# A change to a kernel

A Trainium2 kernel in raw Bass. Each change is traced through the code before it is run; then its result is given, and at the end why.

## The inputs

From the reference program:

~~~python
D_MODEL = 1024
BATCH = 1
SEQ = 2048
DEPTH = 1
DEC_BATCH = 1
DEC_SEQ = 32
PAST_LEN = 4096
CHUNK = 64
Q_BLOCK = 2 * CHUNK
HEAD_DIM = 64
D_R = D_MODEL // 2
D_F = D_MODEL - D_R
D_MIX = D_R + D_F
RWKV_HEADS = D_R // HEAD_DIM
FOX_HEADS = D_F // HEAD_DIM
DECAY_LORA = 64
A_LORA = 64
G_LORA = 128
RWKV_COLS = 3 * D_R + DECAY_LORA + A_LORA + G_LORA
FOX_COLS = 3 * D_F + FOX_HEADS + D_F
IN_COLS = RWKV_COLS + FOX_COLS
SHIFT = 2
N_EXPERTS = 32
N_GROUPS = 4
EXPERTS_PER_GROUP = N_EXPERTS // N_GROUPS
TOP_K = 2
D_EXPERT = D_MODEL // 2
MOE_BLOCK = 128
ALPHA = (2 * DEPTH) ** 0.25
BETA = (8 * DEPTH) ** -0.25
FORGET_BIAS = 3.0
LN_EPS = 1e-5
GN_EPS = 64e-5
QK_EPS = 1e-6
SCALE = HEAD_DIM ** -0.5
kernel_name = 'hybrid_rwkv7_fox_grouped_moe_stream_step'
~~~

The reference program's inputs, by name, type and shape:

~~~text
x_prompt: float32 [1, 2048, 1024]
x_sample: float32 [1, 32, 1024]
cache_fox_k: float32 [1, 1, 4096, 8, 64]
cache_fox_v: float32 [1, 1, 4096, 8, 64]
cache_fox_logf: float32 [1, 1, 4096, 8]
state_rwkv: float32 [1, 1, 8, 64, 64]
state_rwkv_shift: float32 [1, 1, 1, 1792]
w_in: float32 [1, 1024, 3848]
rwkv_mu: float32 [1, 1792]
rwkv_w0: float32 [1, 512]
rwkv_w2: float32 [1, 64, 512]
rwkv_a0: float32 [1, 512]
rwkv_a2: float32 [1, 64, 512]
rwkv_g2: float32 [1, 128, 512]
rwkv_k_k: float32 [1, 512]
rwkv_k_a: float32 [1, 512]
rwkv_r_k: float32 [1, 8, 64]
rwkv_lnx_w: float32 [1, 512]
rwkv_lnx_b: float32 [1, 512]
fox_b_f: float32 [1, 8]
fox_q_g: float32 [1, 64]
fox_k_g: float32 [1, 64]
w_out: float32 [1, 1024, 1024]
ln1_g: float32 [1, 1024]
ln1_b: float32 [1, 1024]
ln2_g: float32 [1, 1024]
ln2_b: float32 [1, 1024]
router_w: float32 [1024, 32]
router_b: float32 [32]
moe_w1: float32 [1, 32, 1024, 512]
moe_w3: float32 [1, 32, 1024, 512]
moe_w2: float32 [1, 32, 512, 1024]
~~~

## The kernel

This version passes the check below. Parts that the changes do not touch are left out, as marked.

~~~python
from contextlib import ExitStack
import concourse.bass as bass
from concourse import mybir
F32 = mybir.dt.float32
I32 = mybir.dt.int32
U32 = mybir.dt.uint32
ALU = mybir.AluOpType
ACT = mybir.ActivationFunctionType
AX_X = mybir.AxisListType.X
P = 128
D = 1024
KD = D // P
SEQ = 2048
NEW = 32
PAST = 4096
NT = SEQ // P
# ... lines 17 to 19 left out
DH = 64
DG = HEADS * DH
PAIRS = HEADS // 2
# ... lines 23 to 42 left out
    def __init__(self, sem, names, ahead=1):
        self.sem, self.names, self.ahead, self.at = sem, names, ahead, 0
        assert len(set(names)) == len(names)
    def begin(self, eng):
        eng.nop().then_inc(self.sem, self.ahead * len(self.names))
    def done(self, name):
        assert self.names[self.at % len(self.names)] == name, (self.names[self.at % len(self.names)], name)
        self.at += 1
        return self.sem, 1
    def after(self, name, t):
        return self.sem, (t + self.ahead) * len(self.names) + self.names.index(name) + 1
def hold(eng, sem):
    eng.sem_inc(sem, 1)
def begin_stores(eng, stored, per_tile=16):
# ... lines 57 to 64 left out
    keep = {}
    def sb(name, shape, dt=F32):
        keep[name] = ctx.enter_context(nc.sbuf_tensor(name, shape, dt))
        return keep[name]
    ready = ctx.enter_context(nc.semaphore("constants_ready"))
    keep["constants_ready"] = ready
    ident, ones, upto, before, after = (sb(n, [P, P]) for n in ("ident", "ones", "upto", "before", "after"))
    halves, causal = sb("halves", [P, P]), sb("causal", [P, P])
# ... lines 73 to 75 left out
    sb("logits", [P, TILES, EXPERTS])
# ... lines 77 to 79 left out
    sb("row", [P, TILES, 2], I32)
# ... lines 81 to 118 left out
def fox_projection(nc, io, keep):
    with ExitStack() as ctx:
        def sb(name, shape, dt=F32):
            return ctx.enter_context(nc.sbuf_tensor(name, shape, dt))
        def sem(name):
            return ctx.enter_context(nc.semaphore(name))
        psum = [ctx.enter_context(nc.psum_tensor(f"fp{b}", [P, 512], F32)) for b in range(8)]
        X, Q, K, V, G, S, T = psum[0:2], psum[2], psum[3], psum[4], psum[5], psum[6], psum[7]
# ... lines 127 to 142 left out
        negc = sb("f_negc", [P, HEADS])
        qT = sb("f_qT", [P, 2, DG])
        kT = sb("f_kT", [P, 2, DG])
        cT = sb("f_cT", [HEADS, 2, P])
# ... lines 147 to 161 left out
        block = ctx.enter_context(nc.Block())
# ... lines 163 to 206 left out
        def _(pool):
            pool.wait_ge(*xpe.after("xT1", NT - 2))
            pool.memset(x[:, 0, :], 0.0).then_inc(pool_ready, 1)
# ... lines 210 to 293 left out
        def _(eng):
# ... lines 295 to 300 left out
            def tile(t, slot, j):
# ... lines 302 to 329 left out
                eng.reciprocal(ss[:, 2, :], ss[:, 1, :]).then_inc(*dve.done("rs"))
                eng.wait_ge(*dve.after("rs", t))
                eng.wait_ge(*pe.after("qT", t - 1))
                for n, (name, out, g) in enumerate((("q", qn[:, :], qg), ("k", kn[:, slot, :], kg))):
                    heads = out.rearrange("p (h d) -> p h d", d=DH)
# ... lines 335 to 340 left out
                eng.wait_ge(*pe.after("cT", t))
                eng.tensor_copy(cT[:, slot, :], S[0:HEADS, 128:128 + P]).then_inc(*dve.done("cT"))
                eng.wait_ge(*pe.after("kT", t))
                eng.tensor_copy(kT[:, slot, :], T[:, :]).then_inc(*dve.done("kT"))
            with eng.Fori(0, NT // 2) as j:
                for slot in (0, 1):
                    tile(2 * j + slot, slot, j)
            eng.wait_ge(*dve.after("carry", NT - 1))
            eng.memset(carry[:, :], 0.0).then_inc(carry_zeroed, 1)
            eng.wait_ge(carry_zeroed, 3)
            tile(NT, 0, NT // 2)
# ... lines 352 to 362 stand in the diff
        g2 = sb("r_g2", [P, DG])
        mu = sb("r_mu", [P, RCH])
        par = sb("r_par", [P, 7, PAIRS])
        one_ka = sb("r_one_ka", [P, PAIRS])
        x = sb("r_x", [P, 2, D])
        xT = sb("r_xT", [P, KD, P])
        pr = sb("r_pr", [P, RCH, P + 1])
        last = sb("r_last", [P, RCH])
# ... lines 371 to 373 left out
        def quad(name):
# ... lines 375 to 406 left out
        cleared = sem("r_cleared")
# ... lines 408 to 439 left out
        def emptied(uses, engines, step, t):
            i = [u[0] for u in uses].index(step)
            found = []
            for b in uses[i][1]:
                before = [u for u in uses[:i] if b in u[1]]
                u = before[-1] if before else [u for u in uses if b in u[1]][-1]
                found.append(engines[u[2][0]].after(u[2][1], t if before else t - 1))
            return found
# ... lines 448 to 451 left out
        def eight(tile, at=0):
# ... lines 453 to 462 left out
        block = ctx.enter_context(nc.Block())
# ... lines 464 to 632 left out
            def turn(u, name, bank, src, made):
                eng.wait_ge(*made)
                pre_free(name, u)
                for p in range(PAIRS):
                    mm = eng.transpose(pre_bank(bank)[:, p * P:(p + 1) * P], src[:, p, :], ident)
                mm.then_inc(*pre.done(name))
# ... lines 639 to 991 left out
        def _(eng):
# ... lines 993 to 999 left out
            eng.tensor_tensor(eye[:, :], keep["ident"][:, 0:C], keep["ident"][:, C:P], ALU.add).then_inc(eye_made, 1)
            for c in (0, 1):
                h = half_of(c)
                eng.tensor_copy(earlier[h, 0, :], keep["before"][h, h])
                eng.tensor_copy(earlier[h, 1, :], keep["upto"][h, h])
                eng.tensor_copy(later[h, :], keep["after"][h, h])
# ... lines 1006 to 1056 left out
                put(pdve, "nmax", u, eng.tensor_scalar(nrm[:, :, :], nrm[:, :, :], 1e-12, None, ALU.max))
# ... lines 1058 to 1082 left out
            def values(u):
                shift(u, "v", pre.after("vT", u - 1))
# ... lines 1085 to 1094 left out
            def masked(u):
# ... lines 1096 to 1099 left out
                def row(m, n=C):
# ... lines 1101 to 1156 left out
            def rest(t, s, j, *names):
# ... lines 1158 to 1183 left out
            def tile(t, slot, j, first=False, following=True):
                u, s = t + 1, 1 - slot
                def before(*names):
# ... lines 1187 to 1223 left out
                if following:
                    received(u, s)
                    masked(u)
# ... lines 1227 to 1229 left out
                    eng.wait_ge(state_pe, 2)
                    eng.tensor_copy(st[:, :, :], PA[:, 1, 0:PAIRS * DH].rearrange("p (a v) -> p a v", a=PAIRS))\
                       .then_inc(state_dve, 1)
            run(eng, prepare, tile)
            rest(NT, 0, NT // 2, "yc", "ysq", "var", "rstd", "y1", "y2", "y3", "y4", "out")
# ... lines 1235 to 1453 stand in the diff
    HG = HEADS // 2
    with ExitStack() as ctx:
        def sb(name, shape, dt=F32):
            return ctx.enter_context(nc.sbuf_tensor(name, shape, dt))
        def sem(name):
            return ctx.enter_context(nc.semaphore(name))
        bank = [ctx.enter_context(nc.psum_tensor(f"sp{b}", [P, 512], F32)) for b in range(8)]
# ... lines 1461 to 1463 left out
        negc = sb("c_negc", [HEADS, NEW])
# ... lines 1465 to 1471 left out
        kT = sb("c_kT", [P, 2, DG])
        v = sb("c_v", [P, CT + 1, DG])
        logit = sb("c_logit", [P, 2, KEYS])
        nmax = sb("c_nmax", [P, 2])
        total = sb("c_total", [P, 2])
        inv = sb("c_inv", [P, 2])
        pn = sb("c_pn", [P, 2, 2, P])
        pT = sb("c_pT", [P, 2, 2, P])
# ... lines 1480 to 1482 left out
        v_loaded = sem("c_v_loaded")
        made = sem("c_made")
        ready = sem("c_ready")
# ... lines 1486 to 1490 left out
        turned = (bank[3], bank[7])
        final_pe = sem("c_final_pe")
        soft = sem("c_soft")
        exped = sem("c_exped")
# ... lines 1495 to 1499 left out
        block = ctx.enter_context(nc.Block())
# ... lines 1501 to 1503 left out
        def _(sp):
# ... lines 1505 to 1513 left out
            with sp.Fori(0, CT // 2) as j:
                for s in (0, 1):
                    row = sp.snap(j * (-2 * P) + (CT - 1 - s) * P)
# ... lines 1517 to 1536 left out
        def _(eng):
# ... lines 1538 to 1541 left out
            ident = keep["ident"][:, :]
# ... lines 1543 to 1555 left out
            def turn(n, s, turn_no):
                eng.wait_ge(k_loaded[s], 16 * (turn_no + 1))
                if not (isinstance(n, int) and n < 2):
                    eng.wait_ge(*tact.after("T", n - 2))
                for a in range(PAIRS):
                    mm = eng.transpose(turned[s][:, a * P:(a + 1) * P], kc[:, s, a * P:(a + 1) * P], ident)
                mm.then_inc(*tpe.done("T"))
# ... lines 1563 to 1594 left out
            eng.wait_ge(v_loaded, 16)
            def turn_p(n, s, w=P):
                if not (isinstance(n, int) and n < 2):
                    eng.wait_ge(*vact.after("T", n - 2))
# ... lines 1599 to 1601 left out
                mm.then_inc(*vtpe.done("T"))
            def values(n, s, stop, w=P):
                tile = CT - 1 - n if isinstance(n, int) else eng.snap(n * -1 + (CT - 1))
                eng.wait_ge(*vact.after("T", n))
# ... lines 1606 to 1613 left out
            with eng.Fori(0, CT // 2 - 1) as j:
                for s in (0, 1):
                    turn_p(2 * j + s + 1, 1 - s)
                    values(2 * j + s, s, False)
            turn_p(CT - 1, 1)
            values(CT - 2, 0, False)
            turn_p(CT, 0, NEW)
            values(CT - 1, 1, False)
# ... lines 1622 to 1627 stand in the diff
            def turned_keys(n, s):
                eng.wait_ge(*tpe.after("T", n))
                eng.wait_ge(*kpe.after("s", n - 2))
                eng.copy(kT[:, s, :], turned[s][:, :]).then_inc(*tact.done("T"))
            def keys(n, s):
                eng.wait_ge(*kpe.after("s", n))
                eng.copy(logit[:, :, bass.ds(n * P, P)], bank[4][:, 0:2 * P].rearrange("p (g t) -> p g t", g=2))\
# ... lines 1635 to 1644 left out
            eng.copy(logit[:, :, PAST:KEYS], bank[4][:, 0:2 * P].rearrange("p (g t) -> p g t", g=2)[:, :, 0:NEW])\
               .then_inc(exped, 1)
            for g in (0, 1):
                eng.wait_ge(soft, g + 1)
                eng.activation(logit[:, g, :], logit[:, g, :], ACT.Exp, bias=nmax[:, g:g + 1],
                               accum_out=total[:, g:g + 1]).then_inc(exped, 1)
            def values(n, s, w=P):
                eng.wait_ge(*vtpe.after("T", n))
                eng.wait_ge(*vpe.after("o", n - 2))
                eng.copy(pT[0:w, s, :, :], turned_p[s][0:w, 0:2 * P].rearrange("p (g t) -> p g t", g=2))\
                   .then_inc(*vact.done("T"))
# ... lines 1656 to 1660 left out
        def _(eng):
# ... lines 1662 to 1675 left out
            for h in range(HEADS):
                a, e = divmod(h, 2)
                rows, i = slice(e * DH, (e + 1) * DH), h % HG
# ... lines 1679 to 1686 left out
            def values(n, s, w=P):
                eng.wait_ge(*vtpe.after("T", n - 2))
                for g in (0, 1):
                    eng.tensor_scalar(pn[:, s, g, 0:w], logit[:, g, bass.ds(n * P, w)], inv[:, g:g + 1], None, ALU.mult)\
                       .then_inc(*vdve.done(f"p{g}"))
# ... lines 1692 to 1696 left out
            eng.tensor_copy(keep["fy"][0:NEW, NT, :], bank[5][0:NEW, :])
def normalise(eng, dve, held, act_after, z, stats, mv, std, t):
    for half in (0, 1):
# ... lines 1700 to 1710 left out
def mix(nc, io, keep):
    with ExitStack() as ctx:
        def sb(name, shape, dt=F32):
            return ctx.enter_context(nc.sbuf_tensor(name, shape, dt))
        def sem(name):
            return ctx.enter_context(nc.semaphore(name))
# ... lines 1717 to 1733 left out
        loaded = [sem(f"m_loaded{s}") for s in (0, 1)]
# ... lines 1735 to 1743 left out
        block = ctx.enter_context(nc.Block())
# ... lines 1745 to 1782 left out
        def _(eng):
            eng.memset(keep["fy"][NEW:2 * NEW, NT, :], 0.0).then_inc(rest_zeroed, 1)
            eng.memset(keep["fy"][DH:P, NT, :], 0.0).then_inc(rest_zeroed, 1)
            eng.wait_ge(rest_zeroed, 2)
            eng.wait_ge(*dve.after("z1", NT - 2))
            eng.memset(x[:, 0, :], 0.0).then_inc(rows_padded, 1)
# ... lines 1789 to 1854 left out
                eng.tensor_tensor(f[:, :].unsqueeze(1), keep["fy"][:, bass.ds(t, 1), :], og[:, slot, :].unsqueeze(1),
                                  ALU.mult).then_inc(*mdve.done("f"))
# ... lines 1857 to 1875 left out
        def sb(name, shape, dt=F32):
            return ctx.enter_context(nc.sbuf_tensor(name, shape, dt))
        def sem(name):
            return ctx.enter_context(nc.semaphore(name))
        before = [ctx.enter_context(nc.psum_tensor(f"t_before{s}", [P, 512], F32)) for s in (0, 1)]
        total = [ctx.enter_context(nc.psum_tensor(f"t_total{s}", [P, 512], F32)) for s in (0, 1)]
        rb = sb("t_rb", [P, EXPERTS])
        score, sel, selm, gm, both, rank, base = (sb("t_" + n, [P, TILES, EXPERTS]) for n in (
            "score", "sel", "selm", "gm", "both", "rank", "base"))
# ... lines 1885 to 1891 left out
        bias_loaded, scored, padded, ranked = sem("t_bias_loaded"), sem("t_scored"), sem("t_padded"), sem("t_ranked")
        steps = sem("t_steps")
# ... lines 1894 to 1896 left out
        block = ctx.enter_context(nc.Block())
        @block.sync
        def _(sp):
            with nc.allow_non_contiguous_dma(reason="one row for all partitions"):
                sp.dma_start(rb[:, :], io["router_b"].unsqueeze(0).broadcast_to([P, EXPERTS])).then_inc(bias_loaded, 16)
        @block.gpsimd
        def _(eng):
            eng.memset(gs[:, :, :], FAR).then_inc(padded, 1)
        @block.scalar
        def _(eng):
            eng.activation(score[:, :, :], keep["logits"][:, :, :], ACT.Sigmoid).then_inc(scored, 1)
        @block.tensor
        def _(eng):
            eng.wait_ge(picked, 1)
            cols = NT * EXPERTS
            for s, (rows, tiles) in enumerate(((P, slice(0, NT)), (NEW, slice(NT, TILES)))):
                n = (tiles.stop - tiles.start) * EXPERTS
                rhs = both[0:rows, tiles, :].rearrange("p t e -> p (t e)")
                eng.matmul(before[s][:, 0:n], keep["before"][0:rows, :], rhs, start=True, stop=True)
                eng.matmul(total[s][:, 0:n], keep["ones"][0:rows, :], rhs, start=True, stop=True).then_inc(ranked, 1)
# ... lines 1917 to 1979 left out
        def sb(name, shape, dt=F32):
            return ctx.enter_context(nc.sbuf_tensor(name, shape, dt))
        def sem(name):
            return ctx.enter_context(nc.semaphore(name))
# ... lines 1984 to 1986 left out
        end, first = sb("d_end", [P, EXPERTS]), sb("d_first", [P, EXPERTS])
# ... lines 1988 to 1995 left out
        count_i, count = sb("d_count_i", [P, P], I32), sb("d_count", [P, P])
# ... lines 1997 to 1999 left out
        numbered, steps, marked, placed = sem("d_numbered"), sem("d_steps"), sem("d_marked"), sem("d_placed")
        block = ctx.enter_context(nc.Block())
# ... lines 2002 to 2058 left out
        def _(eng):
            eng.wait_ge(marked, 1)
            for n in range(N2):
                rows = P if n < 2 * NT else NEW
                mm = eng.matmul(frames[:, 0:BLOCKS], in_row[0:rows, n, :], in_block[0:rows, n, :],
                                start=(n == 0), stop=(n == N2 - 1))
            mm.then_inc(placed, 1)
        @block.gpsimd
        def _(eng):
            eng.iota(count_i[:, :], pattern=[[1, P]], base=0, channel_multiplier=0).then_inc(numbered, 1)
            eng.wait_ge(numbered, 1)
            eng.iota(frame_i[:, :], pattern=[[P, TILES], [0, 2]], base=0, channel_multiplier=1).then_inc(numbered, 1)
def experts(nc, io, keep):
    with ExitStack() as ctx:
        def sb(name, shape, dt=F32):
            return ctx.enter_context(nc.sbuf_tensor(name, shape, dt))
        def sem(name):
            return ctx.enter_context(nc.semaphore(name))
# ... lines 2077 to 2109 left out
        block = ctx.enter_context(nc.Block())
# ... lines 2111 to 2307 left out
def combine(nc, io, keep):
    with ExitStack() as ctx:
        def sb(name, shape, dt=F32):
            return ctx.enter_context(nc.sbuf_tensor(name, shape, dt))
        def sem(name):
            return ctx.enter_context(nc.semaphore(name))
        SLOTS = 4
# ... lines 2315 to 2318 left out
        scaled = sb("z_scaled", [P, P])
        diag = sb("z_diag", [P, SLOTS, 2, P])
# ... lines 2321 to 2332 left out
        done = Steps(sem("z_done_steps"), ["gain", "out"])
        block = ctx.enter_context(nc.Block())
        HALF = D // 2
        def turn(t):
            return t % SLOTS, t // SLOTS
# ... lines 2338 to 2363 left out
        def _(eng):
            pool.begin(eng)
            def gather(t):
                s, _ = turn(t)
                rows = NEW if t == NT else P
# ... lines 2369 to 2429 left out
        def _(eng):
            dve.begin(eng)
            done.begin(eng)
            eng.tensor_scalar(scaled[:, :], keep["ident"][:, :], ALPHA, None, ALU.mult).then_inc(scaled_made, 1)
# ... lines 2434 to 2437 left out
            def finish(t):
                s, _ = turn(t)
                eng.wait_ge(*act.after("norm", t))
                put(done, "gain", t, eng.tensor_tensor(z[:, s, :], z[:, s, :], gain[:, :], ALU.mult))
                eng.tensor_tensor(z[:, s, 0:HALF], z[:, s, 0:HALF], offset[:, 0:HALF], ALU.add).then_inc(*done.done("out"))
            for t in range(TILES):
                s, _ = turn(t)
                eng.wait_ge(*pe.after("sum", t))
# ... lines 2446 to 2456 left out
            finish(NT)
def build(nc, io):
    with ExitStack() as ctx:
        keep = constants(nc, ctx)
        for name in ("w_rwkv", "w_out"):
            keep[name + "_loaded"] = ctx.enter_context(nc.semaphore(name + "_loaded"))
        with ExitStack() as inner:
            keep["w_rwkv"] = inner.enter_context(nc.sbuf_tensor("w_rwkv", [P, KD, RCOLS], F32))
# ... lines 2465 to 2473 stand in the diff
        dispatch(nc, io, keep)
        experts(nc, io, keep)
        combine(nc, io, keep)
_INS = ['x_prompt', 'x_sample', 'cache_fox_k', 'cache_fox_v', 'cache_fox_logf', 'state_rwkv', 'state_rwkv_shift',
        'w_in', 'rwkv_mu', 'rwkv_w0', 'rwkv_w2', 'rwkv_a0', 'rwkv_a2', 'rwkv_g2', 'rwkv_k_k', 'rwkv_k_a', 'rwkv_r_k',
        'rwkv_lnx_w', 'rwkv_lnx_b', 'fox_b_f', 'fox_q_g', 'fox_k_g', 'w_out', 'ln1_g', 'ln1_b', 'ln2_g', 'ln2_b',
        'router_w', 'router_b', 'moe_w1', 'moe_w3', 'moe_w2']
_OUTS = [('y_prompt', (1, SEQ, D), (1, SEQ, D)), ('y_sample', (1, NEW, D), (1, NEW, D)),
         ('p_k', (SEQ, DG), (1, 1, SEQ, HEADS, DH)), ('p_v', (SEQ, DG), (1, 1, SEQ, HEADS, DH)),
# ... lines 2483 to 2495 left out
    arrays, io = {}, {}
# ... lines 2497 to 2499 left out
        io[name] = nc.dram_tensor(f"in_{name}", a.shape, mybir.dt.from_np(a.dtype), kind="ExternalInput").ap()
    for name, shape, _ in _OUTS:
        io[name] = nc.dram_tensor(f"out_{name}", shape, F32, kind="ExternalOutput").ap()
    for name, shape, dt in _SCRATCH:
        io[name] = nc.dram_tensor(f"scratch_{name}", shape, dt, kind="Internal").ap()
# ... lines 2505 to 2507 left out
~~~

## The check

Each version is built for the chip and then run in the instruction-level simulator with its race detector on. The run must end, and the outputs must be finite and agree with the reference within bounds. A version can fail by a data race, a semaphore race, a deadlock, NaN or inf, wrong values, a read of memory that it has not written, or a refusal by the build. The simulator fills memory that was never written with NaN and refuses most reads of bytes that still belong to an earlier tile.

## Change 1, to the kernel above

~~~diff
--- before.py
+++ after.py
@@ -352,11 +352,13 @@
 C = 64
 LEVELS = 6
 def rwkv(nc, io, keep):
+    semaphores = []
     with ExitStack() as ctx:
         def sb(name, shape, dt=F32):
             return ctx.enter_context(nc.sbuf_tensor(name, shape, dt))
         def sem(name):
-            return ctx.enter_context(nc.semaphore(name))
+            semaphores.append(nc.alloc_semaphore(name=name))
+            return semaphores[-1]
         PA, PB, CA, CB = (ctx.enter_context(nc.psum_tensor(f"rp_{n}", [P, 2, 512], F32)) for n in ("pa", "pb", "ca", "cb"))
         w = keep["w_rwkv"]
         w2 = sb("r_w2", [P, DG])
@@ -1235,219 +1237,334 @@
             eng.wait_ge(state_pe, 3)
             eng.wait_ge(state_dma, 16)
             eng.tensor_copy(io_st[:, :, :], PA[0:DH, 0, :].rearrange("v (h k) -> v h k", h=HEADS)).then_inc(state_dve, 1)
+    keep["spent"] = semaphores
 def fox_prompt(nc, io, keep):
     with ExitStack() as ctx:
         def sb(name, shape, dt=F32):
             return ctx.enter_context(nc.sbuf_tensor(name, shape, dt))
         def sem(name):
             return ctx.enter_context(nc.semaphore(name))
-        logits = ctx.enter_context(nc.psum_tensor("a_logits", [P, SEQ], F32))
-        turned = [ctx.enter_context(nc.psum_tensor(f"a_turned{b}", [P, 512], F32)) for b in range(2)]
+        BANDS = NT // 2
+        LATE = 6 * P
+        HALF = SEQ // 2
+        V_PIECES = 4
+        slot_of_band = [0, 1] + [2 + b % 2 for b in range(2, BANDS)]
+        slot_base = [0, 6 * P, 20 * P, 74 * P]
+        slot_end = 136 * P
+        score = [[ctx.enter_context(nc.psum_tensor(f"a_score{c}{e}", [P, 512], F32)) for e in (0, 1)] for c in (0, 1)]
+        turned = [ctx.enter_context(nc.psum_tensor(f"a_turned{b}", [P, 512], F32)) for b in range(3)]
         oT = ctx.enter_context(nc.psum_tensor("a_oT", [P, 512], F32))
-        o = ctx.enter_context(nc.psum_tensor("a_o", [P, 512], F32))
-        q = sb("a_q", [DH + 1, 2, SEQ])
-        k = sb("a_k", [DH + 1, 2, SEQ])
-        v = sb("a_v", [P, 2, NT, DH])
-        halves_sb = sb("a_halves", [P, 2, P])
-        two_idents = sb("a_two_idents", [P, DH])
-        pr = sb("a_p", [P, 2, SEQ])
-        pT = sb("a_pT", [P, 2, SEQ])
-        nmax = sb("a_nmax", [P, 2])
-        total = sb("a_total", [P, 2])
-        inv = sb("a_inv", [P, 2])
+        q = sb("a_q", [P, 2, SEQ])
+        k = sb("a_k", [P, 2, SEQ])
+        v = sb("a_v", [P, NT, P])
+        negc = sb("a_negc", [P, 2, 2, SEQ])
+        diag = sb("a_diag", [P, 4, 2, P])
+        z = sb("a_z", [P, slot_end])
+        pT = sb("a_pT", [P, 4, 512])
+        low = sb("a_low", [P, 4, 2, 2, 5])
+        total = sb("a_total", [P, 4, 2, 4])
+        inv = sb("a_inv", [P, 2, 4])
+        sums = sb("a_sums", [P, 2, 4])
+        oT_sb = sb("a_oT_sb", [P, 2, 2 * P])
         fy = keep["fy"]
-        idents_stacked = sem("a_idents_stacked")
-        v_loaded = [sem(f"a_v_loaded{s}") for s in (0, 1)]
-        qk_loaded = [sem(f"a_qk_loaded{s}") for s in (0, 1)]
-        ones_set = sem("a_ones_set")
-        quads = [-(-(t + 1) // 4) for t in range(NT)]
-        all_quads = [(t, c) for t in range(NT) for c in range(quads[t])]
-        owner = {(t, c): 2 * c < quads[t] for t, c in all_quads}
-        half = SEQ // 2
-        first_col = [half * (t % 2) if (t + 1) * P <= half else 0 for t in range(NT)]
-        def tensor_steps():
-            done = set()
-            for t in range(NT + 1):
-                if t < NT and t not in done:
-                    yield "s", t, 0
-                if t > 0:
-                    for c in range(quads[t - 1]):
-                        yield "T", t - 1, c
-                        if c == 0 and t > 1:
-                            yield "f", t - 2, 0
-                        if c == quads[t - 1] - 1 and (t + 2) * P <= half:
-                            done.add(t + 1)
-                            yield "s", t + 1, 0
-                        if c > 0:
-                            yield "o", t - 1, c - 1
-                    yield "o", t - 1, quads[t - 1] - 1
-            yield "f", NT - 1, 0
-        pe_names = [{"s": f"s{t}", "T": f"T{t}_{c}", "o": f"o{t}", "f": f"f{t}"}[kind] for kind, t, c in tensor_steps()
-                    if kind != "o" or c == quads[t] - 1]
-        dve_names, act_names = [], []
-        for t in range(NT + 1):
-            if t < NT:
-                dve_names.append(f"max{t}")
-            if t > 1:
-                dve_names.append(f"f{t - 2}")
-            if t > 0:
-                for c in range(quads[t - 1]):
-                    (act_names if owner[t - 1, c] else dve_names).append(f"T{t - 1}_{c}")
-                dve_names += [f"inv{t - 1}", f"oT{t - 1}"]
-            if t < NT:
-                act_names.append(f"exp{t}")
-        dve_names.append(f"f{NT - 1}")
-        pe = Steps(sem("a_pe_steps"), pe_names, ahead=2)
-        act = Steps(sem("a_act_steps"), act_names)
-        dve = Steps(sem("a_dve_steps"), dve_names)
-        def logits_read(t, h):
-            if t == 0:
-                return act.after(f"exp{NT - 1}", h - 1)
-            return act.after(f"exp{t - 2 if (t + 1) * P <= half else t - 1}", h)
-        def emptied(n, h):
-            if n >= 2:
-                t, c = all_quads[n - 2]
-                return (act if owner[t, c] else dve).after(f"T{t}_{c}", h)
-            t, c = all_quads[n - 2]
-            return (act if owner[t, c] else dve).after(f"T{t}_{c}", h - 1)
+        early_loaded = [sem(f"a_early_loaded{s}") for s in (0, 1)]
+        late_loaded = [sem(f"a_late_loaded{s}") for s in (0, 1)]
+        v_loaded = [sem(f"a_v_loaded{p}") for p in range(V_PIECES)]
+        masked = sem("a_masked")
+        scored = sem("a_scored")
+        reduced = sem("a_reduced")
+        exped = sem("a_exped")
+        turned_done = sem("a_turned_done")
+        act_copied = sem("a_act_copied")
+        dve_copied = sem("a_dve_copied")
+        attended = sem("a_attended")
+        summed = sem("a_summed")
+        inverted = sem("a_inverted")
+        oT_read = sem("a_oT_read")
+        turned_back = sem("a_turned_back")
+        scaled = sem("a_scaled")
+        def chunks(t):
+            n = (t + 1) * P
+            return [(t, c, min(512, n - 512 * c)) for c in range(-(-n // 512))]
+        def schedule():
+            def score_groups(bands):
+                every = [x for b in bands for t in (2 * b, 2 * b + 1) for x in chunks(t)]
+                return [every[i:i + 2] for i in range(0, len(every), 2)]
+            ready = []
+            def scores(j, group):
+                yield "S", j, group
+                for t, c, m in group:
+                    if c == len(chunks(t)) - 1:
+                        ready.extend((h, t, e, j) for h in range(-(-(t + 1) * P // HALF)) for e in (0, 1))
+                        ready.sort()
+            def exps(n):
+                for h, t, e, j in ready[:n]:
+                    yield "E", j, t, e, h
+                del ready[:n]
+            lag, back = [], []
+            for group in score_groups((0, 1, 2)):
+                yield from scores(0, group)
+            yield from exps(len(ready))
+            for j in range(PAIRS):
+                for bands, following in (((0, 1, 2), (3,)), ((3,), (4,)), ((4,), (5,)), ((5,), (6,)), ((6,), (7,)),
+                                         ((7,), (0, 1, 2))):
+                    of = j + (bands[0] == 7)
+                    groups = score_groups(following) if of < PAIRS else []
+                    duos = [(b, i) for b in bands for i in range(0, 2 * b + 2, 2)]
+                    due = [g * (len(duos) - 2) // max(1, len(groups)) for g in range(len(groups))]
+                    for n, (b, i) in enumerate(duos):
+                        yield "T", j, b, i, "act"
+                        yield "T", j, b, i + 1, "dve"
+                        yield from exps(2)
+                        for g, at in enumerate(due):
+                            if at == n:
+                                yield from scores(of, groups[g])
+                        now, lag = lag, [(j, b, i), (j, b, i + 1)]
+                        yield from (("V", *x) for x in now)
+                        yield from back
+                        back = [("O", *x[:2]) for x in now if x[2] == 2 * x[1] + 1]
+                    yield from exps(len(ready))
+            yield from (("V", *x) for x in lag)
+            yield "O", PAIRS - 1, BANDS - 1
+        steps = list(schedule())
+        parts, read_at, last_read = [], {}, {}
+        chunk_no, unit_free, mask_no, mask_free = {}, [], {}, []
+        turn_no, slots, copy_of = {}, [], {}
+        exp_no, value_no, back_no = {}, {}, {}
+        for kind, j, *rest in steps:
+            if kind == "S":
+                for t, c, m in rest[0]:
+                    chunk_no[j, t, c] = len(chunk_no)
+                    last = c == len(chunks(t)) - 1
+                    pieces = ([("plain", 0, m - P * last)] if m > P * last else []) + ([("diag", m - P, P)] if last else [])
+                    for what, at, n in pieces:
+                        for e in (0, 1):
+                            parts.append((j, t, c, e, what))
+                            read_at[j, t, c, e, what] = len(parts)
+                    unit_free.append([read_at[j, t, c, e, pieces[-1][0]] for e in (0, 1)])
+                    if last:
+                        mask_no[j, t] = len(mask_no)
+                        mask_free.append(len(parts))
+                        last_read[j, t] = [len(parts) - 1, len(parts)]
+            elif kind == "E":
+                exp_no[(j, *rest)] = len(exp_no) + 1
+            elif kind == "T":
+                b, i, who = rest
+                turn_no[j, b, i] = len(slots)
+                mine = sum(s[1] == who for s in slots) + 1
+                slots.append((act_copied if who == "act" else dve_copied, who, mine))
+                copy_of[j, b, i] = (slots[-1][0], mine)
+            elif kind == "V":
+                value_no[(j, *rest)] = len(value_no) + 1
+            else:
+                back_no[j, rest[0]] = (len(slots), len(back_no) + 1)
+                slots.append((scaled, "back", len(back_no)))
+        turns_made = {key: n + 1 for n, key in enumerate(sorted(turn_no, key=turn_no.get))}
+        quads_seen = {key: n for n, key in enumerate(sorted(turn_no, key=turn_no.get))}
+        def cols(b, tt, e, a, m):
+            at = slot_base[slot_of_band[b]] + (tt * 2 * (2 * b + 1) + e * (2 * b + 1 + tt)) * P
+            return z[:, at + a:at + a + m]
+        def former_user(j, b):
+            if b >= 4:
+                return j, b - 2
+            if j == 0:
+                return None
+            return j - 1, {0: 0, 1: 1, 2: 6, 3: 7}[b]
         block = ctx.enter_context(nc.Block())
         @block.sync
         def _(sp):
-            with sp.Fori(0, PAIRS) as j:
+            def queries_and_keys(j):
+                par = j % 2
+                if j > 1:
+                    sp.wait_ge(reduced, last_read[j - 2, NT - 1][1])
+                for a, b, loaded in ((0, LATE, early_loaded[par]), (LATE, SEQ, late_loaded[par])):
+                    sp.dma_start(q[:, par, a:b], io["qT"][j, :, a:b]).then_inc(loaded, 16)
+                    sp.dma_start(k[:, par, a:b], io["kT"][j, :, a:b]).then_inc(loaded, 16)
+                    for e in (0, 1):
+                        sp.dma_start(negc[:, par, e, a:b], io["cT"][2 * j + e:2 * j + e + 1, a:b].broadcast_to([P, b - a]))\
+                          .then_inc(loaded, 16)
+            def values(j):
+                n = NT // V_PIECES
+                for p in range(V_PIECES):
+                    if j > 0:
+                        sp.wait_ge(attended, value_no[j - 1, BANDS - 1, (p + 1) * n - 1])
+                    with nc.allow_non_contiguous_dma(reason="two heads of a row"):
+                        sp.dma_start(v[:, p * n:(p + 1) * n, :], io["p_v"].rearrange("(n p) c -> p n c", p=P)
+                                     [:, p * n:(p + 1) * n, j * P:(j + 1) * P]).then_inc(v_loaded[p], 16)
+            queries_and_keys(0)
+            values(0)
+            queries_and_keys(1)
+            for j in range(1, PAIRS):
+                values(j)
+                if j + 1 < PAIRS:
+                    queries_and_keys(j + 1)
+        @block.gpsimd
+        def _(pool):
+            nc.clear_and_free_semaphores(keep["spent"])
+            for kind, j, *rest in steps:
+                if kind != "S":
+                    continue
+                for t, c, m in rest[0]:
+                    if c < len(chunks(t)) - 1:
+                        continue
+                    par, n = j % 2, mask_no[j, t]
+                    pool.wait_ge((early_loaded if (t + 1) * P <= LATE else late_loaded)[par], 64 * (j // 2 + 1))
+                    if n > 3:
+                        pool.wait_ge(reduced, mask_free[n - 4])
+                    pool.tensor_tensor(diag[:, n % 4, :, :], negc[:, par, :, t * P:(t + 1) * P],
+                                       keep["causal"][:, :].unsqueeze(1).broadcast_to([P, 2, P]), ALU.add)\
+                        .then_inc(masked, 1)
+        @block.tensor
+        def _(eng):
+            ident = keep["ident"][:, :]
+            def scores(j, group):
+                par = j % 2
+                for t, c, m in group:
+                    if c == 0:
+                        eng.wait_ge((early_loaded if (t + 1) * P <= LATE else late_loaded)[par], 64 * (j // 2 + 1))
+                    n = chunk_no[j, t, c]
+                    for e in (0, 1):
+                        rows = slice(e * DH, (e + 1) * DH)
+                        if n > 1:
+                            eng.wait_ge(reduced, unit_free[n - 2][e])
+                        eng.matmul(score[n % 2][e][:, 0:m], q[rows, par, t * P:(t + 1) * P],
+                                   k[rows, par, c * 512:c * 512 + m], start=True, stop=True).then_inc(scored, 1)
+            def turn(j, b, i):
+                if i == 0 or i * P == HALF:
+                    tiles = (0, 1) if i < 2 * b + 1 else (1,)
+                    eng.wait_ge(exped, max(exp_no[j, 2 * b + tt, e, i * P // HALF] for tt in tiles for e in (0, 1)))
+                n = turn_no[j, b, i]
+                if n > 2:
+                    eng.wait_ge(slots[n - 3][0], slots[n - 3][2])
+                for tt in ((0, 1) if i < 2 * b + 1 else (1,)):
+                    for e in (0, 1):
+                        mm = eng.transpose(turned[n % 3][:, (2 * e + tt) * P:(2 * e + tt + 1) * P],
+                                           cols(b, tt, e, i * P, P), ident)
+                mm.then_inc(turned_done, 1)
+            def attend(j, b, i):
+                if i % 4 == 0 and b == i // 2:
+                    eng.wait_ge(v_loaded[i // 4], 16 * (j + 1))
+                if i == 0 and (j, b) != (0, 0):
+                    eng.wait_ge(oT_read, j * BANDS + b)
+                eng.wait_ge(*copy_of[j, b, i])
+                first = P if i == 2 * b + 1 else 0
+                r = quads_seen[j, b, i] % 4
                 for e in (0, 1):
-                    sp.wait_ge(*pe.after(f"s{NT - 1}", 2 * j + e - 2))
                     rows = slice(e * DH, (e + 1) * DH)
-                    sp.dma_start(q[0:DH, e, :], io["qT"][bass.ds(j, 1), rows, 0:SEQ].rearrange("a p t -> p (a t)"))\
-                      .then_inc(qk_loaded[e], 16)
-                    sp.dma_start(k[0:DH, e, :], io["kT"][bass.ds(j, 1), rows, 0:SEQ].rearrange("a p t -> p (a t)"))\
-                      .then_inc(qk_loaded[e], 16)
-                    sp.dma_start(k[DH:DH + 1, e, :], io["cT"][bass.ds(2 * j + e, 1), 0:SEQ]).then_inc(qk_loaded[e], 16)
-                    sp.wait_ge(*pe.after(f"o{NT - 1}", 2 * j + e - 2))
-                    sp.dma_start(v[:, e, :, :], io["p_v"].rearrange("(n p) c -> p n c", p=P)
-                                 [:, :, bass.ds(j * P + e * DH, DH)]).then_inc(v_loaded[e], 16)
-            sp.dma_start(keep["w_out"][:, :, :], io["w_out"][0].rearrange("(c p) n -> p c n", p=P))\
-              .then_inc(keep["w_out_loaded"], 16)
-        @block.gpsimd
-        def _(eng):
-            eng.memset(q[DH:DH + 1, :, :], 1.0).then_inc(ones_set, 1)
-        @block.tensor
-        def _(eng):
-            pe.begin(eng)
-            eng.wait_ge(ones_set, 1)
-            eng.wait_ge(idents_stacked, 1)
-            def head(h, e, j):
-                eng.wait_ge(qk_loaded[e], 48 * (j + 1))
-                def scores(t):
-                    if t != 1:
-                        eng.wait_ge(*logits_read(t, h))
-                    n, at = (t + 1) * P, first_col[t]
-                    for a in range(0, n, 512):
-                        m = min(512, n - a)
-                        last = a + m == n
-                        mm = eng.matmul(logits[:, at + a:at + a + m], q[:, e, t * P:(t + 1) * P], k[:, e, a:a + m],
-                                        start=True, stop=not last)
-                    eng.matmul(logits[:, at + n - P:at + n], keep["ident"][:, :], keep["causal"][:, :], start=False, stop=True)\
-                       .then_inc(*pe.done(f"s{t}"))
-                def turn(t, c):
+                    mm = eng.matmul(oT[rows, first:2 * P], v[:, i, rows], pT[:, r, e * 2 * P + first:(e + 1) * 2 * P],
+                                    start=(i == 0), stop=(i == 2 * b + 1))
+                mm.then_inc(attended, 1)
+            def turn_back(j, b):
+                n, count = back_no[j, b]
+                eng.wait_ge(oT_read, count)
+                eng.wait_ge(slots[n - 3][0], slots[n - 3][2])
+                for tt in (0, 1):
+                    mm = eng.transpose(turned[n % 3][:, tt * P:(tt + 1) * P], oT_sb[:, count % 2, tt * P:(tt + 1) * P], ident)
+                mm.then_inc(turned_back, 1)
+            for kind, *what in steps:
+                if kind == "S":
+                    scores(*what)
+                elif kind == "T":
+                    turn(*what[0:3])
+                elif kind == "V":
+                    attend(*what)
+                elif kind == "O":
+                    turn_back(*what)
+        def empty_turned(eng, copy, j, b, i):
+            eng.wait_ge(turned_done, turns_made[j, b, i])
+            n, quad = turn_no[j, b, i], quads_seen[j, b, i]
+            if quad > 3:
+                eng.wait_ge(attended, quad - 3)
+            if i < 2 * b + 1:
+                return copy(pT[:, quad % 4, :], turned[n % 3][:, :])
+            return copy(pT[:, quad % 4, :].rearrange("p (e t) -> p e t", e=2)[:, :, P:2 * P],
+                        turned[n % 3][:, :].rearrange("p (e t) -> p e t", e=2)[:, :, P:2 * P])
+        @block.scalar
+        def _(eng):
+            def exponent(j, t, e, h):
+                b, tt = divmod(t, 2)
+                s = slot_of_band[b]
+                n = (t + 1) * P
+                a, m = h * HALF, min(HALF, n - h * HALF)
+                eng.wait_ge(reduced, last_read[j, t][e])
+                prev = former_user(j, b)
+                if prev is not None:
+                    eng.wait_ge(inverted, prev[0] * BANDS + prev[1] + 1)
+                lowest = low[:, s, tt, e, len(chunks(t)):len(chunks(t)) + 1] if n % 512 != P else \
+                    low[:, s, tt, e, len(chunks(t)) - 1:len(chunks(t))]
+                eng.activation(cols(b, tt, e, a, m), cols(b, tt, e, a, m), ACT.Exp, bias=lowest, scale=-1.0,
+                               accum_out=total[:, s, h, 2 * tt + e:2 * tt + e + 1]).then_inc(exped, 1)
+            for kind, *what in steps:
+                if kind == "E":
+                    exponent(*what)
+                elif kind == "T" and what[3] == "act":
+                    empty_turned(eng, eng.copy, *what[0:3]).then_inc(act_copied, 1)
+        @block.vector
+        def _(eng):
+            def reduce(j, group):
+                par = j % 2
+                for t, c, m in group:
+                    b, tt = divmod(t, 2)
+                    s = slot_of_band[b]
+                    last = c == len(chunks(t)) - 1
+                    n = chunk_no[j, t, c]
+                    prev = former_user(j, b)
                     if c == 0:
-                        eng.wait_ge(*act.after(f"exp{t}", h))
-                    n = all_quads.index((t, c))
-                    eng.wait_ge(*emptied(n, h))
-                    for i in range(min(4, t + 1 - 4 * c)):
-                        mm = eng.transpose(turned[n % 2][:, i * P:(i + 1) * P],
-                                           pr[:, t % 2, (4 * c + i) * P:(4 * c + i + 1) * P], keep["ident"][:, :])
-                    mm.then_inc(*pe.done(f"T{t}_{c}"))
-                def attend(t, c):
-                    if c == 0:
-                        eng.wait_ge(*(dve.after(f"oT{t - 1}", h) if t else dve.after(f"oT{NT - 1}", h - 1)))
-                        if t == 0:
-                            eng.wait_ge(v_loaded[e], 16 * (j + 1))
-                    eng.wait_ge(*(act if owner[t, c] else dve).after(f"T{t}_{c}", h))
-                    for i in range(4 * c, min(4 * c + 4, t + 1)):
-                        side = slice(i % 2 * DH, (i % 2 + 1) * DH)
-                        mm = eng.matmul(oT[side, 0:P], v[:, e, i, :], pT[:, t % 2, i * P:(i + 1) * P],
-                                        start=(i < 2), stop=(i >= t - 1))
-                    if c == quads[t] - 1:
-                        mm.then_inc(*pe.done(f"o{t}"))
-                def turn_back(t):
-                    eng.wait_ge(*dve.after(f"oT{t}", h))
-                    eng.wait_ge(*(dve.after(f"f{t - 1}", h) if t else dve.after(f"f{NT - 1}", h - 1)))
-                    rows = P if t else DH
-                    eng.matmul(o[:, 0:DH], halves_sb[0:rows, t % 2, :], two_idents[0:rows, :], start=True, stop=True)\
-                       .then_inc(*pe.done(f"f{t}"))
-                for kind, t, c in tensor_steps():
-                    if kind == "f":
-                        turn_back(t)
-                    elif kind == "s":
-                        scores(t)
-                    elif kind == "T":
-                        turn(t, c)
-                    else:
-                        attend(t, c)
-            with eng.Fori(0, PAIRS) as j:
-                for e in (0, 1):
-                    head(2 * j + e, e, j)
-        def empty_quad(eng, copy, t, c, h):
-            n = min(4, t + 1 - 4 * c) * P
-            eng.wait_ge(*pe.after(f"T{t}_{c}", h))
-            eng.wait_ge(*(pe.after(f"o{t - 2}", h) if t > 1 else pe.after(f"o{NT - 2 + t}", h - 1)))
-            return copy(pT[:, t % 2, 4 * c * P:4 * c * P + n], turned[all_quads.index((t, c)) % 2][:, 0:n])
-        @block.scalar
-        def _(eng):
-            act.begin(eng)
-            def head(h, e, j):
-                for t in range(NT + 1):
-                    if t > 0:
-                        for c in range(quads[t - 1]):
-                            if owner[t - 1, c]:
-                                empty_quad(eng, eng.copy, t - 1, c, h).then_inc(*act.done(f"T{t - 1}_{c}"))
-                    if t < NT:
-                        n = (t + 1) * P
-                        eng.wait_ge(*dve.after(f"max{t}", h))
-                        prev = (t - 2, h) if t > 1 else (NT - 2 + t, h - 1)
-                        eng.wait_ge(*pe.after(f"o{prev[0]}", prev[1]))
-                        eng.wait_ge(*dve.after(f"inv{prev[0]}", prev[1]))
-                        eng.activation(pr[:, t % 2, 0:n], logits[:, first_col[t]:first_col[t] + n], ACT.Exp, bias=nmax[:, t % 2:t % 2 + 1],
-                                       accum_out=total[:, t % 2:t % 2 + 1]).then_inc(*act.done(f"exp{t}"))
-            with eng.Fori(0, PAIRS) as j:
-                for e in (0, 1):
-                    head(2 * j + e, e, j)
-        @block.vector
-        def _(eng):
-            eng.tensor_tensor(two_idents[:, :], keep["ident"][:, 0:DH], keep["ident"][:, DH:P], ALU.add)\
-               .then_inc(idents_stacked, 1)
-            dve.begin(eng)
-            def head(h, e, j):
-                def finish(t):
-                    eng.wait_ge(*pe.after(f"f{t}", h))
-                    eng.wait_ge(*dve.after(f"inv{t}", h))
-                    eng.tensor_scalar(fy[:, t, bass.ds(h * DH, DH)], o[:, 0:DH], inv[:, t % 2:t % 2 + 1], None,
-                                      ALU.mult).then_inc(*dve.done(f"f{t}"))
-                for t in range(NT + 1):
-                    if t < NT:
-                        n = (t + 1) * P
-                        eng.wait_ge(*pe.after(f"s{t}", h))
-                        prev = (t - 2, h) if t > 1 else (NT - 2 + t, h - 1)
-                        eng.wait_ge(*act.after(f"exp{prev[0]}", prev[1]))
-                        eng.tensor_reduce(nmax[:, t % 2:t % 2 + 1], logits[:, first_col[t]:first_col[t] + n], AX_X,
-                                          ALU.max, negate=True).then_inc(*dve.done(f"max{t}"))
-                    if t > 1:
-                        finish(t - 2)
-                    if t > 0:
-                        u = t - 1
-                        for c in range(quads[u]):
-                            if not owner[u, c]:
-                                empty_quad(eng, eng.tensor_copy, u, c, h).then_inc(*dve.done(f"T{u}_{c}"))
-                        eng.wait_ge(*act.after(f"exp{u}", h))
-                        eng.reciprocal(inv[:, u % 2:u % 2 + 1], total[:, u % 2:u % 2 + 1])\
-                           .then_inc(*dve.done(f"inv{u}"))
-                        eng.wait_ge(*pe.after(f"o{u}", h))
-                        rows = P if u else DH
-                        eng.tensor_copy(halves_sb[0:rows, u % 2, :], oT[0:rows, 0:P]).then_inc(*dve.done(f"oT{u}"))
-                finish(NT - 1)
-            with eng.Fori(0, PAIRS) as j:
-                for e in (0, 1):
-                    head(2 * j + e, e, j)
+                        eng.wait_ge((early_loaded if (t + 1) * P <= LATE else late_loaded)[par], 64 * (j // 2 + 1))
+                        if prev is not None:
+                            eng.wait_ge(turned_done, turns_made[(*prev, 2 * prev[1] + 1)])
+                    plain = m - P * last
+                    step = c
+                    for what, at, width in (("plain", 0, plain), ("diag", plain, P)):
+                        if not width or (what == "diag" and not last):
+                            continue
+                        for e in (0, 1):
+                            if what == "plain" or not plain:
+                                eng.wait_ge(scored, 2 * n + 1 + e)
+                            if what == "diag":
+                                eng.wait_ge(masked, mask_no[j, t] + 1)
+                            if step > 0:
+                                before = (j, t, c, e, "plain") if what == "diag" and plain else (j, t, c - 1, e, "plain")
+                                eng.wait_ge(reduced, read_at[before])
+                            a = c * 512 + at
+                            eng.tensor_tensor_reduce(
+                                out=cols(b, tt, e, a, width), in0=score[n % 2][e][:, at:at + width],
+                                in1=negc[:, par, e, a:a + width] if what == "plain" else diag[:, mask_no[j, t] % 4, e, :],
+                                scale=-1.0, scalar=low[:, s, tt, e, step - 1:step] if step > 0 else 3.0e38,
+                                op0=ALU.add, op1=ALU.min, accum_out=low[:, s, tt, e, step:step + 1]).then_inc(reduced, 1)
+                        step += 1
+            def read_oT(j, b):
+                s, count = slot_of_band[b], j * BANDS + b + 1
+                eng.wait_ge(attended, value_no[j, b, 2 * b + 1])
+                if count > 2:
+                    eng.wait_ge(turned_back, count - 2)
+                eng.tensor_copy(oT_sb[:, count % 2, :], oT[:, 0:2 * P]).then_inc(oT_read, 1)
+                eng.wait_ge(exped, max(n for x, n in exp_no.items() if x[0] == j and x[1] // 2 == b))
+                if count > 2:
+                    eng.wait_ge(scaled, count - 2)
+                if 2 * b >= HALF // P:
+                    eng.tensor_tensor(sums[:, count % 2, :], total[:, s, 0, :], total[:, s, 1, :], ALU.add).then_inc(summed, 1)
+                    eng.wait_ge(summed, j * (BANDS // 2) + b - BANDS // 2 + 1)
+                    eng.reciprocal(inv[:, count % 2, :], sums[:, count % 2, :]).then_inc(inverted, 1)
+                else:
+                    eng.reciprocal(inv[:, count % 2, :], total[:, s, 0, :]).then_inc(inverted, 1)
+            def scale(j, b):
+                n, count = back_no[j, b]
+                eng.wait_ge(turned_back, count)
+                eng.wait_ge(inverted, count)
+                eng.tensor_tensor(fy[:, 2 * b:2 * b + 2, j * P:(j + 1) * P].rearrange("p t (e d) -> p t e d", e=2),
+                                  turned[n % 3][:, 0:2 * P].rearrange("p (t e d) -> p t e d", t=2, e=2),
+                                  inv[:, count % 2, :].rearrange("p (t e) -> p t e", t=2).unsqueeze(3)
+                                  .broadcast_to([P, 2, 2, DH]), ALU.mult).then_inc(scaled, 1)
+            for kind, *what in steps:
+                if kind == "S":
+                    reduce(*what)
+                elif kind == "T" and what[3] == "dve":
+                    empty_turned(eng, eng.tensor_copy, *what[0:3]).then_inc(dve_copied, 1)
+                elif kind == "V" and what[2] == 2 * what[1] + 1:
+                    read_oT(*what[0:2])
+                elif kind == "O":
+                    scale(*what)
 def fox_sample(nc, io, keep):
     CT = PAST // P
     KEYS = PAST + NEW
@@ -1622,6 +1739,8 @@
             values(CT, 0, True, NEW)
         @block.scalar
         def _(eng):
+            eng.dma_start(keep["w_out"][:, :, :], io["w_out"][0].rearrange("(c p) n -> p c n", p=P))\
+               .then_inc(keep["w_out_loaded"], 16)
             tact.begin(eng)
             kact.begin(eng)
             vact.begin(eng)
@@ -2465,9 +2584,9 @@
             fox_projection(nc, io, keep)
             rwkv(nc, io, keep)
         with ExitStack() as inner:
-            keep["w_out"] = inner.enter_context(nc.sbuf_tensor("w_out_sb", [P, KD, D], F32))
             keep["fy"] = inner.enter_context(nc.sbuf_tensor("fy", [P, TILES, DG], F32))
             fox_prompt(nc, io, keep)
+            keep["w_out"] = inner.enter_context(nc.sbuf_tensor("w_out_sb", [P, KD, D], F32))
             fox_sample(nc, io, keep)
             mix(nc, io, keep)
         route(nc, io, keep)
~~~

### Trace

1. Hunks in order.
 - `rwkv`: `sem` now calls `nc.alloc_semaphore`. The semaphores outlive the function and go into `keep["spent"]`.
 - `fox_prompt`: body replaced. PSUM is `score` 2x2, `turned` 3, `oT` 1. SBUF is `q,k,v,negc,diag,z,pT,low,total,inv,sums,oT_sb`. Plain counting semaphores and a Python `schedule()` drive every engine, and Pool clears the spent semaphores.
 - `fox_sample`: the `w_out` DMA now starts on the scalar queue.
 - `build`: `w_out` is allocated after `fox_prompt`.

2. Space. PSUM: 4+3+1 = 8 banks, which fits. SBUF per partition: q 16384, k 16384, v 8192, negc 32768, diag 4096, z 136·512 = 69632, pT 8192, oT_sb 2048, small tiles under 600. The sum is about 158300. `fy` adds 17·512·4 = 34816, giving about 193000. The seven printed constants add 3584 and logits 2176, so about 199000 against roughly 208 KiB = 212992. Most of the remaining constants are left out. `w_out` (32 KiB) would not have fitted, and it moves behind `fox_prompt`. No overflow is shown.

3. Slots in `z`. Band b needs (8b+6)·P columns. Band 0: 0..6P. Band 1: 14P, 6..20P. Bands 2,4,6: at most 54P, 20..74P. Bands 3,5,7: at most 62P, 74..136P. These equal `slot_base` and `slot_end`. `former_user` gives (j,b-2), or 6 and 7 of the previous pair for bands 2 and 3, matching the slots.

4. Does a score write hit a bank that DVE still reads? PE waits `unit_free[n-2][e]`, the index of the last piece of that chunk for e. Parts are numbered plain e0, plain e1, diag e0, diag e1, and the DVE loops run in the same order. For t=4: c=0 plain 512; c=1 has m=128, only diag. The two heads use different row tiles but `score[..][0]` and `score[..][1]`, which are separate banks.

5. Minimum chain. t=0: step 0 diag, n%512 = 128, so `lowest` index is len-1 = 0. t=3: plain step 0, diag step 1, index len = 1. t=4: plain step 0, diag step 1 (plain is skipped by `continue` without increasing step), index 1. t=15: steps 0..3 plain, diag 4, index 4, inside a last dimension of 5. `scalar` is read after `reduced >= read_at[before]`. With no plain piece, `before` is the plain of c-1, which exists. z = -(s+negc+mask), min z = -max, and `Exp` with scale -1 and bias low gives exp(logit-max). The sign of `cT` agrees with the old row added through ones. The causal constant's size is on a left-out line.

6. Mask. Pool writes `diag[n%4]` after `mask_free[n-4]`, the second diag read of four masks earlier, and DVE waits `masked`. All operands are SBUF, legal for Pool. For t≥6 Pool reads columns ≥768, covered by `late_loaded`. PE and DVE also waited on early at t=0 of that pair.

7. Loads. Four DMAs per piece make 64, and waits are 64·(j//2+1), always the full total. Could j=2 increments meet a j=0 wait? They are issued after `last_read[0,15][1]`, which follows all reads and waits of PE, DVE and Pool for j=0. For `v`, piece p waits for V(j-1,7,4p+3), the last reader. First uses are (0,0),(2,4),(4,8),(6,12), exactly `b == i // 2` with i%4 = 0.

8. Turned banks. Turn n waits `slots[n-3]`, whatever its owner, and an O step is numbered in the same list. For i=2b+1 only tt=1 is transposed into columns (2e+1)P, and the copy reads just those halves, so nothing unwritten is read. `attend` starts at `first = P` there. `pT` quad q waits `attended >= q-3`, meaning quad q-4 was consumed. V(q-4) stands at least one duo earlier in the list.

9. `oT`. Heads write partition halves 0-63 and 64-127, each its own quadrants, with start at i=0 over 256 columns. Do the start flags clear each other? The Trainium skill's PSUM page gives clearing per bank and written quadrants, so they do not. The i=0 matmul of band b waits `oT_read >= j*8+b`.

10. Reuse of `z`, `low`, `total`. A new band's c=0 reduce waits for the last turn of the former user, which itself followed its exps. The exp waits `inverted` of the former band, which covers `total`. Turns wait exps at i=0 and at i=8. Band 4, i=8: keys (j,8,e,1) exist since n=1152>1024. Band 3 never reaches i=8.

11. Deadlock by order. Phase (3,) → (4,): six chunks, three groups, due 0,0,1. At n=0: T(3,0), T(3,1), no exps (the list was drained), two groups, V(2,4), V(2,5). At n=1: exps of t=8 wait `inverted` of band 2, issued by DVE at V(2,5), already earlier. Wrap, band 7 → bands 0..2: due 0,1,3,4; band 2's exps need band 6, whose last V is at n=0. Next phase, band 3's exps begin at n=1 after V(7,15) at n=0. SP: qk(j+1) follows v(j), whose waits end in phase (0,1,2) of j, while qk(j+1) is needed in phase (7,). Every wait points to an earlier list entry or to the producer of the same entry.

12. Finish. `read_oT` of count waits `turned_back` and `scaled` of count-2. O(7) of j-1 comes one duo after its V, after V(0,1) of j, whose count-2 is band 6. No cycle. `summed`: b=4,j=0 → 1; b=7,j=3 → 16. `inv` layout 2tt+e matches `(t e)`. The `scale` operands are one PSUM and one SBUF, legal. The last band's O closes the list.

13. Semaphore lifetime. Does the clear on Pool race with `rwkv` waits or late DMA increments? `nc.Block` of `rwkv` closes before `fox_prompt` opens its own. All semaphores of `fox_prompt` are taken before the free, so none is a spent one. `fox_sample` allocates only after that block ends. Whether every store of `rwkv` is awaited stands on left-out lines, and the Trainium skill does not say what a block's end guarantees. This stays the open risk.

14. `w_out`. It is written once, under the same name, with 16 on `w_out_loaded`, after the buffer exists. The wait in `mix` is left out. Its space holds no tile of `fox_sample`, since both are alive together. The queue is SP/ACT class and the copy is plain, so it is legal.

15. Weighing. No printed line gives a race, cycle or wrong index. The riskiest new access is the `z` slot rewrite by `reduce`, closed by `eng.wait_ge(turned_done, turns_made[(*prev, 2 * prev[1] + 1)])`. Next is the clear of spent semaphores, resting on the block boundary. The forecast is a pass, with a semaphore race as the main alternative.

Verdict before the run: it passes the check (chance of passing: 77 in 100).

### Result

The version passed the check. It also gave the right result on a Trainium2 chip.

## Why change 1 passed

A near version failed with a semaphore race:

~~~text
SemaphoreRace: PE (I-8653) waits for semaphore $119 a_early_loaded0 >= 64 but is not ordered after Pool (I-8394) (cleared it to 0), which can make it false again: on hardware the wait may pass before that, after it, or never.
~~~

From that version to this one:

~~~diff
--- before.py
+++ after.py
@@ -1238,5 +1238,5 @@
             eng.wait_ge(state_dma, 16)
             eng.tensor_copy(io_st[:, :, :], PA[0:DH, 0, :].rearrange("v (h k) -> v h k", h=HEADS)).then_inc(state_dve, 1)
-    nc.clear_and_free_semaphores(semaphores)
+    keep["spent"] = semaphores
 def fox_prompt(nc, io, keep):
     with ExitStack() as ctx:
@@ -1401,4 +1401,5 @@
         @block.gpsimd
         def _(pool):
+            nc.clear_and_free_semaphores(keep["spent"])
             for kind, j, *rest in steps:
                 if kind != "S":
~~~

The riskiest place is semaphore reuse. In the near version `nc.clear_and_free_semaphores(semaphores)` stood at the end of `rwkv`, before `fox_prompt` took its own semaphores. The freed numbers could then be given out again. The message shows this for $119: it is `a_early_loaded0`, PE waits on it for 64, and Pool's clear to 0 is not ordered before that wait. The Pool clear therefore came ahead of the new block, and nothing held PE behind it.

The passing version only records `keep["spent"] = semaphores`. Pool clears them as the first statement of its body in `fox_prompt`. By then all of that function's semaphores exist while the spent ones are still allocated, so no `a_` semaphore shares a number with them. `fox_sample` allocates later, after the `fox_prompt` block, and the clear stands inside that block.

That the end of a block orders the engines is likely, judged from the run that passed. The rule comes from the message: a wait and a clear of its semaphore must be ordered, here the wait after the clear. The chip run was also right. No chip run of the near version is shown.

The trace in hindsight. The forecast was right. Step 13 decided it: the semaphores of `fox_prompt` "are taken before the free, so none is a spent one", and `fox_sample` allocates after the block. The recount of the slots (6P, 20P, 74P, 136P), the `low` indices, the `due` lists and the `summed` values 1 and 16 agrees with the code. Step 13 rested on left-out lines for the stores of `rwkv` and on a guarantee of the block's end. Step 5 left the size of the causal constant open, step 2 the remaining constants, and step 14 the wait in `mix`. The pass and the correct chip run settle these for this program.

To carry over. When a change clears and frees semaphores between two blocks, check whether the next block's semaphores can take the freed numbers, and whether every engine that waits on them is ordered after the clear.
